# A change to a kernel

A Trainium2 kernel in raw Bass. Each change is traced through the code before it is run; then its result is given, and at the end why.

## The inputs

From the reference program:

~~~python
D_MODEL = 1024
BATCH = 1
SEQ = 512
DEPTH = 1
HEAD_DIM = 64
ATTN_HEADS = 8
ATTN_WIDTH = ATTN_HEADS * HEAD_DIM
ROPE_DIM = HEAD_DIM // 4
ROPE_THETA = 500000.0
DILATED_PATTERNS = ((128, 1), (512, 4), (2048, 16))
HG_HEADS = 4
HG_EXPAND = 128
HG_VDIM = 128
HG_KDIM = HG_HEADS * HG_EXPAND
HG_WIDTH = HG_HEADS * HG_VDIM
HG_CHUNK = 64
MIX_WIDTH = ATTN_WIDTH + HG_WIDTH
IN_SIZES = (ATTN_WIDTH, ATTN_WIDTH, ATTN_WIDTH, HG_KDIM, HG_KDIM, HG_WIDTH, HG_WIDTH)
IN_COLS = sum(IN_SIZES)
D_FF = 2816
EPS = 1e-6
NEG_INF = -1e30
DEPTH_2 = 2
N_HEADS = 8
N_KV = 2
HPG = N_HEADS // N_KV
ATTN_W = N_HEADS * HEAD_DIM
KV_W = N_KV * HEAD_DIM
CONV_CH = D_MODEL - ATTN_W
CONV_W = 3
D_MIX = ATTN_W + CONV_CH
CMP_BLOCK = 32
CMP_STRIDE = 16
CMP_HIDDEN = 256
SEL_BLOCK = 64
SEL_TOPN = 16
WINDOW = 512
WIN_QBLOCK = 128
SEL_QCHUNK = 64
N_EXPERTS = 8
TOP_K = 2
D_FF_EXPERT = 1408
N_DENSE = (DEPTH_2 + 1) // 2
N_MOE = DEPTH_2 // 2
ALPHA = (2 * DEPTH_2) ** 0.25
LN_EPS = 1e-5
def setup_inputs(seed=0):
    out = dict(first_inputs(seed))
    for name, value in second_inputs(seed + 1).items():
        if name != "x":
            out[name + "_2"] = value
    return out
def setup_inputs(seed=0):
    import zlib
    import numpy as np
    out = dict(_drawn_inputs(seed))
    spreads = {}
    factors = {'ffn1_norm': 3.188,
     'q_norm': 8.0,
     'k_norm': 8.0,
     'hg_out_norm': 4.497,
     'ffn2_norm': 5.525,
     'cmp_pos_2': 5.023,
     'cmp_b1_2': 8.0,
     'cmp_b2_2': 8.0}
    for name, (base, spread) in spreads.items():
        noise = np.random.default_rng([zlib.crc32(name.encode()), seed]).standard_normal(out[name].shape)
        drawn = base * np.exp(spread * noise) if base else spread * noise
        out[name] = jnp.asarray(drawn.astype(out[name].dtype))
    for name, factor in factors.items():
        out[name] = (out[name] * factor).astype(out[name].dtype)
    return out
~~~

## The kernel

This version passes the check below. Parts that the changes do not touch are left out, as marked.

~~~python
from contextlib import ExitStack
import numpy as np
import concourse.bass as bass
from concourse import mybir
F32 = mybir.dt.float32
F32R = mybir.dt.float32r
I32 = mybir.dt.int32
U32 = mybir.dt.uint32
ALU = mybir.AluOpType
ACT = mybir.ActivationFunctionType
AX = mybir.AxisListType
P = 128
S = 512
NT = S // P
D = 1024
KD = D // P
FF = 2816 // P
FF_PARTS = (12, 10)
HD = 64
# ... lines 20 to 29 left out
ALPHA = 4.0 ** 0.25
NE = 8
FE = 1408 // P
CAP = 160
WIDE = 256
TAIL = CAP - P
BLOCKS = -(-S // CAP)
# ... lines 37 to 44 left out
TILE = P * P // P
UPS = 12
NI = UPS + 6
# ... lines 48 to 51 left out
SLOT = 24 * TILE
ITEM = 16 * TILE
IDENT, ONES_D, ONES_H, ROT, HMASK, LESS_D = (P * i for i in range(6))
NCONST = 6 * P
def vector_columns():
    at, col = 0, {}
# ... lines 58 to 67 left out
def stream_plan():
    sizes, first = [], {}
    def stage(name, item_sizes):
# ... lines 71 to 73 left out
        for part, n in enumerate(FF_PARTS):
# ... lines 75 to 93 left out
def build(nc, t, out):
    sizes, first = stream_plan()
    with ExitStack() as ctx:
# ... lines 97 to 100 left out
        consts = sb("consts", [P, NCONST])
        vecs = sb("vecs", [P, NVEC])
        stack1 = ExitStack()
        xT = sb("xT", [P, KD, S], on=stack1)
        xh = sb("xh", [P, KD, S], F32R, on=stack1)
        xl = sb("xl", [P, KD, S], F32R, on=stack1)
        raw = sb("raw", [P, 2, SLOT], on=stack1)
        wh = sb("wh", [P, 2, SLOT], F32R, on=stack1)
        wl = sb("wl", [P, 2, SLOT], F32R, on=stack1)
        rstd = sb("rstd", [P, S], on=stack1)
        with ExitStack() as ffn_scope:
# ... lines 112 to 115 left out
            sq = sb("sq", [P, 4, S], on=ffn_scope)
            ssum = sb("ssum", [P, S], on=ffn_scope)
            scaled = sb("scaled", [P, 2, 2, S], on=ffn_scope)
# ... lines 119 to 169 left out
        with ExitStack() as moe:
# ... lines 171 to 194 left out
            pair = sb("pair", [P, 4, NT], on=moe)
# ... lines 196 to 213 left out
        ps = ctx.enter_context(nc.psum_tensor("ps", [P, 8, S], F32))
        ident = consts[:, IDENT:IDENT + P]
        def vec(name):
            at, n = VCOL[name]
            return vecs[:, at:at + n]
        raw_loaded = [sem("raw_loaded0"), sem("raw_loaded1")]
        hi_ready, lo_ready, item_done, evac_done = (sem(n) for n in ("hi_ready", "lo_ready", "item_done", "evac_done"))
        consts_loaded, vecs_loaded, stored = sem("consts_loaded"), sem("vecs_loaded"), sem("stored")
        x_loaded = [sem(f"x_loaded{i}") for i in range(KD)]
        raw_first, hi_first, lo_first = sem("raw_first"), sem("hi_first"), sem("lo_first")
# ... lines 224 to 226 left out
        x_hi, x_lo = sem("x_hi"), sem("x_lo")
        act_chain, dve_chain = sem("act_chain"), sem("dve_chain")
        n_sum, n_sq, n_stat, n_rstd, n_out, n_mean, n_ctr, n_bias = (sem(n) for n in (
            "n_sum", "n_sq", "n_stat", "n_rstd", "n_out", "n_mean", "n_ctr", "n_bias"))
        RMS = {"ffn1": 0, "mix": 1, "ffn2": 2}
        RMS_GAIN = {"ffn1": "ffn1_norm", "mix": "mix_norm", "ffn2": "ffn2_norm"}
# ... lines 233 to 240 stand in the diff
        for s in splits:
            split_base[s] = at
            at += 4 if s in ("mixed0", "mixed1", "mixed2") else KD
        block = ctx.enter_context(nc.Block())
        def by_part(ap, part):
            return ap.rearrange("p (m k c) -> p m k c", m=2, c=TILE)[:, :, 4 * part:4 * part + 4]
        def item_loop(eng, n0, count, step, peel_last=False, peel_first=False):
            pairs = count // 2
            lo = 1 if n0 == 0 or peel_first else 0
            hi = pairs - 1 if peel_last else pairs
            for j in range(2 * lo):
                step(n0 + j, (n0 + j) % 2, (n0 + j) // 2, j)
# ... lines 253 to 268 left out
        LATE_FIRST = (4, 5, 6, 7, 0, 1, 2, 3)
# ... lines 270 to 278 left out
        def flat(ap):
            return ap.rearrange("p a s -> p (a s)")
# ... lines 281 to 288 left out
        def pe_block1_mixer(pe):
# ... lines 290 to 403 left out
            def product(d):
# ... lines 405 to 413 left out
                for j in range(i + 2):
                    tiles = 2 if j <= i else 1
# ... lines 416 to 532 left out
            def square(c):
                if c >= 2:
                    act.wait_ge(q_normed, c - 1)
                if c % 2 == 0:
                    act.wait_ge(p_evac, c // 2 + 1)
                else:
                    act.wait_ge(evac_done, nq + c // 2 + 1)
                nc.scalar.activation(rnq[:, c % 2], pqk[:, c], ACT.Square).then_inc(q_sq, 1)
# ... lines 541 to 597 left out
            def copy(s):
                c, i = unit1(s)
                if s >= 4:
                    act.wait_ge(b_pv, s // 2 - 1)
                for g in range(2):
                    act.wait_ge(b_turned, 2 * s + g + 1)
                    nc.scalar.copy(pt1[:, (s // 2) % 2, 0:i + 1, g, s % 2],
                                   ps[:, 4 + g, 0:(i + 1) * P].rearrange("p (j q) -> p j q", q=P)).then_inc(b_copied, 1)
# ... lines 606 to 754 left out
        CACC, CSCORE, KEYS = 4, 4, 2
# ... lines 756 to 765 left out
        def pe_mixer(pe, l, mixed_early):
            n0, nb = first[f"cmp{l + 1}"], first[f"conv{l + 1}"]
            u0, t0 = STEPS1 + STEPS * l, NT * l
            def conv(q, lo, hi):
                n, m, bank = nb + q // 2, q % 2, q % 2
# ... lines 771 to 787 left out
            for j in range(4):
# ... lines 789 to 795 left out
                for hh in range(2):
                    for c in range(8):
                        cols = slice(c * 256 + hh * P, c * 256 + hh * P + P)
                        at = (8 * (j % 2) + c) * WIN
                        x2 = win[:, kv, at:at + WIDE]
                        dst = ps[:, CACC + 2 * kv + hh, 0:WIDE]
# ... lines 802 to 891 left out
        def act_mixer(act, chain, l):
            na, n0, nb = (first[f"{name}{l + 1}"] for name in ("in", "cmp", "conv"))
            base = split_base[f"mixed{l + 1}"]
# ... lines 895 to 902 stand in the diff
                    for kv in range(2):
                        act.wait_ge(d_window, 2 * l + kv + 1)
                        nc.scalar.copy(windows(kv)[:, :, 0], wnf.rearrange("p c g n -> p c (g n)")).then_inc(d_hi, 1)
                else:
                    act.wait_ge(item_done, n + 1)
                    dst = qh[:, 2 * j - 2:2 * j] if j < 3 else kh[:]
                    nc.scalar.copy(flat(dst), flat(ps[:, in_bank(l + 1, j):in_bank(l + 1, j) + 2])).then_inc(q_hi, 1)
            n = n0 - 1
            ahead(act_split, n, n % 2, n // 2, ITEM, 0, 1)
# ... lines 912 to 921 left out
            def conv_in(q):
                act.wait_ge(v_half, 6 * l + q // 2 + 1)
                nc.scalar.copy(cz[:, q // 2], ps[:, 0]).then_inc(v_u, 1)
            def half_split(n, h):
                act.wait_ge(raw_loaded[n % 2], (n // 2 + 1) * 16)
                act.wait_ge(item_done, n - 1)
# ... lines 928 to 943 left out
            def copy(s):
                t, i, b, c = unit_of(s)
                if s >= 4:
                    act.wait_ge(b_pv, u0 // 2 + s // 2 - 1)
                for g in range(2):
                    act.wait_ge(b_turned, 2 * (u0 + s) + g + 1)
                    nc.scalar.copy(pt2[:, (s // 2) % 2, 0:i + 1, g, s % 2],
                                   ps[:, 4 + g, 0:(i + 1) * P].rearrange("p (j q) -> p j q", q=P)).then_inc(b_copied, 1)
# ... lines 952 to 958 left out
            for s in range(STEPS + 4):
# ... lines 960 to 977 left out
                for c in range(4):
                    if s == chunk_end(8 + c) + 2:
                        act.wait_ge(v_conv, 4 * l + c + 1)
                        nc.scalar.copy(conv_part(wh, c), cy[:, c]).then_inc(x_hi, 1)
        def dve_mixer(dve, chain, l):
            na, n0, nb = (first[f"{name}{l + 1}"] for name in ("in", "cmp", "conv"))
            base = split_base[f"mixed{l + 1}"]
            u0, t0 = STEPS1 + STEPS * l, NT * l
# ... lines 986 to 994 stand in the diff
                    dve.wait_ge(tables2, 48 * (l + 1))
                    nc.vector.memset(win[:, :, 16 * WIN:].bitcast(F32), 0.0)
                    dve.wait_ge(item_done, n + 1)
                    for kv in range(2):
# ... lines 999 to 1001 left out
                        for g in range(2):
                            src = ps[g * HD:(g + 1) * HD, in_bank(l + 1, 0) + kv].rearrange("p (m c r) -> p c m r", c=8, r=2)
                            for par in range(2):
                                rows = slice(par * HD, par * HD + HD)
# ... lines 1006 to 1017 left out
                        nc.vector.tensor_tensor(lo, wnf.rearrange("p c g n -> p c (g n)"), hi.bitcast(F32),
                                                ALU.subtract).then_inc(d_lo, 1)
# ... lines 1020 to 1091 left out
            for g in range(2):
                src = ps[:, CSCORE + 2 * g:CSCORE + 2 * g + 2].rearrange("p b (i c x) -> p (b i) c x", i=2, c=4)
# ... lines 1094 to 1188 left out
        at = 0
# ... lines 1190 to 1193 left out
        iota, upper, ones, iota8, fold = (tab[n] for n in ("iota", "upper", "ones", "iota8", "fold"))
# ... lines 1195 to 1640 left out
                    nc.vector.tensor_tensor(sidx[:], nxt[:, 2], tab["shift"], ALU.add).then_inc(e_sidx, 1)
# ... lines 1642 to 1710 left out
        def _(sp):
# ... lines 1712 to 1714 left out
            def load_items(n0, count, size, source):
                def step(n, slot, half, j):
# ... lines 1717 to 1745 left out
        def act_split(n, slot, half, size):
# ... lines 1747 to 1750 left out
        def dve_split(n, slot, half, size):
            nc.vector.wait_ge(hi_ready, n + 1)
            nc.vector.tensor_tensor(wl[:, slot, 0:size], raw[:, slot, 0:size], wh[:, slot, 0:size].bitcast(F32),
                                    ALU.subtract).then_inc(lo_ready, 1)
        def ahead(split, n, slot, half, size, j, count):
            if isinstance(j, int) and j == count - 1:
                if n + 1 == len(sizes):
                    return
                size = sizes[n + 1]
            split(n + 1, 1 - slot, half + slot, size)
# ... lines 1761 to 1768 left out
        def _(pool):
            def sum_squares(name):
                at = 8 * RMS[name]
                pool.wait_ge(r_sq, at + 1)
                nc.gpsimd.tensor_copy(ssum[:], sq[:, 0]).then_inc(r_sum, 1)
                for c in range(1, KD):
                    pool.wait_ge(r_sq, at + c + 1)
                    pool.wait_ge(r_sum, at + c)
                    nc.gpsimd.tensor_tensor(ssum[:], ssum[:], sq[:, c % 4], ALU.add).then_inc(r_sum, 1)
# ... lines 1778 to 1780 left out
            pool.wait_ge(x_lo, split_base["mix"] + KD)
# ... lines 1782 to 1785 left out
            for c in range(8):
                pool.wait_ge(q_normed, c + 1)
                if c:
                    pool.wait_ge(q_done, c)
                for to, source in ((0, HD // 8), (HD // 8, 0), (HD, HD + HD // 8), (HD + HD // 8, HD)):
# ... lines 1791 to 1815 stand in the diff
                pool.dma_start(cmask[:], t["cmask"]).then_inc(tables2, 16)
                pool.dma_start(cmpw[:], t[f"cmpw{l}"]).then_inc(tables2, 16)
            sum_squares("ffn2")
            for l, name in enumerate(("ln_in", "ln2_0")):
                norm_sums(name, first[f"ffn{l + 2}_down1"] + 3)
                pool.wait_ge(x_lo, split_base[name] + KD)
# ... lines 1822 to 1831 left out
        def _(act):
            chain = Chain(act, act_chain)
            act.dma_start(vecs[:], t["vecs"]).then_inc(vecs_loaded, 16)
            for c in range(KD):
                act.dma_start(xT[:, c], t["xT"][:, c]).then_inc(x_loaded[c], 16)
            act.dma_start(consts[:], t["consts"]).then_inc(consts_loaded, 16)
            def rms_hi(name, c):
                nc.scalar.activation(xh[:, c], xT[:, c], ACT.Copy, scale=vec(RMS_GAIN[name])[:, c:c + 1]).then_inc(x_hi, 1)
            def rms_square(name, c, i=None):
# ... lines 1841 to 1843 left out
                elif at:
                    act.wait_ge(r_sum, at)
                nc.scalar.activation(sq[:, i % 4], xT[:, c], ACT.Square).then_inc(r_sq, 1)
            def rms_rstd(name):
                act.wait_ge(r_stat, RMS[name] + 1)
                chain.then(nc.scalar.activation(rstd[:], ps[:, 2], ACT.Ln, bias=EPS))
                nc.scalar.activation(rstd[:], rstd[:], ACT.Exp, scale=-0.5).then_inc(r_rstd, 1)
# ... lines 1851 to 1873 stand in the diff
                for part, count in enumerate(FF_PARTS):
# ... lines 1875 to 1881 stand in the diff
                            act.wait_ge(u_ready, j + (u0 + 1))
                            src = scaled[:, slot, 0]
                        else:
                            act.wait_ge(item_done, n + 1)
                            src = ps[:, 4 * slot]
                        nc.scalar.activation(silu_t[:, slot], src, ACT.Silu).then_inc(silu_ready, 1)
# ... lines 1888 to 1891 left out
                        dst = ah[:, j] if isinstance(j, int) else ah[:, bass.ds(j, 1)].rearrange("p o s -> p (o s)")
                        nc.scalar.copy(dst, gated[:, slot]).then_inc(hidden_hi, 1)
                    item_loop(act, n0, count, up, peel_last=True, peel_first=part == 0)
                    size = 2 * count * TILE
                    def down(n, slot, half, j):
                        ahead(act_split, n, slot, half, size, j, 4)
# ... lines 1898 to 1902 left out
                    if part:
                        for j in range(4):
                            n = first[f"{name}_down{part}"] + j
# ... lines 1906 to 1912 stand in the diff
                for j in range(4):
# ... lines 1914 to 1920 stand in the diff
                for c in range(4 * part, 4 * part + 4):
                    act.wait_ge(x_loaded[c], 16)
                    rms_hi("ffn1", c)
                    if c % 4 == 0:
                        act.wait_ge(raw_loaded[0] if part else raw_first, 16)
                        nc.scalar.copy(by_part(wh[:, 0, 0:ITEM], part), by_part(raw[:, 0, 0:ITEM], part)).then_inc(
                            hi_ready if part else hi_first, 1)
# ... lines 1928 to 1940 left out
            for j in range(4):
# ... lines 1942 to 1944 left out
                pair = LATE_FIRST[2 * j:2 * j + 2]
                if j == 3:
                    act.wait_ge(item_done, n + 1)
# ... lines 1948 to 1958 left out
            ffn("ffn2", FF, norm="ln_in")
            act_mixer(act, chain, 0)
            out_items(1, "ln1_0")
            ffn("ffn3", 2 * FF, norm="ln2_0")
# ... lines 1963 to 1966 left out
        def _(dve):
            chain = Chain(dve, dve_chain)
            def rms_lo(name, c, i=None):
# ... lines 1970 to 2009 stand in the diff
                                dve.wait_ge(r_rstd, RMS[name] + 1)
                            dve.wait_ge(item_done, n + 1)
                            nc.vector.tensor_tensor(scaled[:, slot, 0], ps[:, 4 * slot], rstd[:], ALU.mult).then_inc(u_ready, 1)
                            nc.vector.tensor_tensor(scaled[:, slot, 1], ps[:, 4 * slot + 1], rstd[:], ALU.mult).then_inc(evac_done, 1)
                            dve.wait_ge(silu_ready, u + 1)
                            dve.wait_ge(evac_done, n + 1)
                            nc.vector.tensor_tensor(gated[:, slot], silu_t[:, slot], scaled[:, slot, 1],
                                                    ALU.mult).then_inc(gated_ready, 1)
                            dve.wait_ge(gated_ready, u + 1)
                        else:
                            dve.wait_ge(silu_ready, u + 1)
                            if not (isinstance(u, int) and u < 2):
# ... lines 2022 to 2025 left out
                        if isinstance(j, int):
                            hi, lo = ah[:, j], al[:, j]
                        else:
                            hi, lo = (a[:, bass.ds(j, 1)].rearrange("p o s -> p (o s)") for a in (ah, al))
                        nc.vector.tensor_tensor(lo, gated[:, slot], hi.bitcast(F32),
                                                ALU.subtract).then_inc(hidden_lo, 1)
# ... lines 2032 to 2040 stand in the diff
                        if part and after:
                            dve.wait_ge(evac_done, n + 1)
                            for c in (2 * j, 2 * j + 1):
                                rms_lo(after, c)
                    if part:
# ... lines 2046 to 2048 left out
                        if norm_name:
                            norm(norm_name, n)
                    else:
                        item_loop(dve, first[f"{name}_down{part}"], 4, down, peel_last=True)
            def add_to_x(n, slot, j, old, new):
                dve.wait_ge(item_done, n + 1)
# ... lines 2055 to 2074 stand in the diff
            for part in range(2):
                for c in range(4 * part, 4 * part + 4):
                    rms_lo("ffn1", c)
                    if c % 4 == 0:
                        dve.wait_ge(hi_ready if part else hi_first, 1)
                        nc.vector.tensor_tensor(by_part(wl[:, 0, 0:ITEM], part), by_part(raw[:, 0, 0:ITEM], part),
                                                by_part(wh[:, 0, 0:ITEM].bitcast(F32), part), ALU.subtract).then_inc(
                                                    lo_ready if part else lo_first, 1)
            ffn("ffn1", 0, 1.0, 0.5, "mix")
            for j in range(8):
# ... lines 2085 to 2095 left out
                dve.wait_ge(item_done, n + 1)
                if j < 6:
                    dst = (hf, hq, hg)[j // 2][:, 2 * (j % 2):2 * (j % 2) + 2]
                    nc.vector.tensor_tensor(dst, ps[:, 4 * slot:4 * slot + 2], rstd[:].unsqueeze(1).to_broadcast([P, 2, S]),
                                            ALU.mult).then_inc(evac_done, 1)
                else:
                    nc.vector.tensor_tensor(itok[:, j - 6], ps[:, 4 * slot:4 * slot + 2].rearrange("p a (b c) -> p (a b) c", b=2),
                                            rtok[:].unsqueeze(2).to_broadcast([P, NT, 256]), ALU.mult).then_inc(evac_done, 1)
# ... lines 2104 to 2117 left out
            ffn("ffn3", 2 * FF, ALPHA, 1.0, norm_name="ln2_0")
# ... lines 2119 to 2122 left out
        def _(pe):
            def split_product(dst, hi_w, lo_w, hi_x, lo_x, k, last_k):
                nc.tensor.matmul(dst, hi_w, hi_x, start=(k == 0), stop=False)
                nc.tensor.matmul(dst, hi_w, lo_x, start=False, stop=False)
                return nc.tensor.matmul(dst, lo_w, hi_x, start=False, stop=(k == last_k))
            def wait_item(n):
                pe.wait_ge(lo_ready, n + 1)
# ... lines 2130 to 2153 stand in the diff
                nc.tensor.matmul(ps[:, 2], consts[:, ONES_D:ONES_D + P], ssum[:], start=True, stop=True).then_inc(r_stat, 1)
            def columns(stage, count, chunks, hi_x, lo_x, ready, base, order=None, rms=None, norm=None):
# ... lines 2156 to 2164 stand in the diff
                        for m in range(2):
                            tile = slice((m * chunks + k) * TILE, (m * chunks + k + 1) * TILE)
                            mm = split_product(ps[:, 4 * slot + m], wh[:, slot, tile], wl[:, slot, tile],
# ... lines 2168 to 2179 stand in the diff
                    if last and norm:
                        norm_end(norm, n)
                item_loop(pe, first[stage], count, step, peel_first=True)
            def mixed_products(l, n, units):
                slot, bank = n % 2, 4 * ((n - first[f"out{l}"]) % 2)
                for m, i, k in units:
                    if n == first[f"out{l}"] and m == 0:
                        if k >= 4:
                            pe.wait_ge(x_lo, split_base[f"mixed{l}"] + i + 1)
                        if k == 0:
                            pe.wait_ge(o_lo, NT * l)
                    hi_x, lo_x = (conv_part(wh, k - 4), conv_part(wl, k - 4)) if k >= 4 else (qh[:, k], ql[:, k])
# ... lines 2192 to 2195 left out
            def mixed_early(l, s):
                n = first[f"out{l}"]
                if s == EARLY[0][0]:
                    pe.wait_ge(lo_ready, n + 1)
# ... lines 2200 to 2203 left out
            def mixed_columns(l, norm):
                for j in range(4):
                    n = first[f"out{l}"] + j
                    if j == 0:
                        mixed_products(l, n, first_units[EARLY[-1][2]:]).then_inc(item_done, 1)
                        continue
# ... lines 2210 to 2218 stand in the diff
            def in_columns(l, norm):
# ... lines 2220 to 2232 stand in the diff
            def tokens(n, width):
                slot = n % 2
                wait_item(n)
                for tt in range(NT):
                    if width == 256:
                        dst = ps[:, 4 * slot + tt // 2, (tt % 2) * 256:(tt % 2) * 256 + 256]
                    else:
                        dst = ps[:, 4 * slot + tt, 0:width]
                    tok = slice(tt * P, (tt + 1) * P)
                    for k in range(KD):
                        cols = slice(k * width, (k + 1) * width)
# ... lines 2244 to 2246 left out
                mm.then_inc(item_done, 1)
            def ffn(name, split, ups, norm=None):
                for part, count in enumerate(FF_PARTS):
                    columns(f"{name}_up{part}", count, KD, xh, xl, x_lo, split_base[split],
                            order=LATE_FIRST if name == "ffn2" and part == 0 else None,
# ... lines 2252 to 2284 left out
def expert_layout(wg, wu, wd):
# ... lines 2286 to 2288 left out
        cols = slice(starts[grp], starts[grp + 1])
# ... lines 2290 to 2293 left out
    order = [[starts[2 * j + b] + HD * g + c for b in range(2) for c in range(HD)] for j in range(3) for g in range(4 if j < 2 else 3)]
# ... lines 2295 to 2298 left out
def shape_constants():
    p = np.arange(P)[:, None]
    q = np.arange(P)[None, :]
    consts = np.zeros((P, NCONST), np.float32)
# ... lines 2303 to 2306 left out
    half = HD // 8
# ... lines 2308 to 2312 left out
    count = (dist <= 128) * 1 + (dist % 4 == 0) * 1 + (dist % 16 == 0) * 1
    count = np.where(dist >= 0, count, 0)
# ... lines 2315 to 2341 left out
        at, n = VCOL[name]
# ... lines 2343 to 2419 left out
~~~

## The check

Each version is built for the chip and then run in the instruction-level simulator with its race detector on. The run must end, and the outputs must be finite and agree with the reference within bounds. A version can fail by a data race, a semaphore race, a deadlock, NaN or inf, wrong values, a read of memory that it has not written, or a refusal by the build. The simulator fills memory that was never written with NaN and refuses most reads of bytes that still belong to an earlier tile.

## Change 1, to the kernel above

~~~diff
--- before.py
+++ after.py
@@ -233,8 +233,15 @@
         LN = {"ln_in": 0, "ln1_0": 1, "ln2_0": 2, "ln1_1": 3}
         LN_AFFINE = {"ln_in": ("ln_in_g", "ln_in_b"), "ln1_0": ("ln1_g0", "ln1_b0"), "ln2_0": ("ln2_g0", "ln2_b0"),
                      "ln1_1": ("ln1_g1", "ln1_b1")}
-        LN_SUMS, LN_SQUARES = 10, 9
-        squares_of = [sq[:, c] for c in range(4)] + [scaled[:, c // 2, c % 2] for c in range(4)]
+        LN_SUMS, LN_SQUARES = 7, 6
+        LN_PE = {"mean": 1, "half": 2, "rest": 3, "seven": 4}
+        LN_VEC = {"shift": 1, "six": 5, "rest": 6, "squares": 8, "centre": 10}
+        square_pairs = [sq[:, 0:2], sq[:, 2:4], scaled[:, 0]]
+        square_six, square_seven = scaled[:, 1, 0], scaled[:, 1, 1]
+        def pe_step(i, step):
+            return 4 * i + LN_PE[step]
+        def vec_step(i, step, k=0):
+            return 16 * i + LN_VEC[step] + k
         part_sum, part_square, mean_square = ssum, gated[:, 0], gated[:, 1]
         splits = ["ffn1", "mix", "mixed0", "ffn2", "ln_in", "mixed1", "ln1_0", "ln2_0", "mixed2", "tok"]
         split_base, at = {}, 0
@@ -895,8 +902,6 @@
             u0, t0 = STEPS1 + STEPS * l, NT * l
             for j in range(4):
                 n = na + j
-                if j == 0:
-                    ahead(act_split, n, n % 2, n // 2, ITEM, j, 4)
                 if j < 3:
                     act_split(n + 2, n % 2, (n + 2) // 2, sizes[n + 2])
                 if j == 0:
@@ -986,9 +991,7 @@
             taps = vec(f"conv{l}")
             for j in range(4):
                 n = na + j
-                if j == 0:
-                    ahead(dve_split, n, n % 2, n // 2, ITEM, j, 4)
-                else:
+                if j:
                     if j < 3:
                         dve_split(n + 2, n % 2, (n + 2) // 2, sizes[n + 2])
                 if j == 0:
@@ -1791,25 +1794,21 @@
                     pool.dma_start(turned[to:to + HD // 8], pqk[source:source + HD // 8, c]).then_inc(q_turned, 16)
             def norm_sums(name, n):
                 i = LN[name]
-                for c in range(6):
-                    pool.wait_ge(evac_done, n - 2 + c // 2)
-                    if c == 0:
-                        ins = nc.gpsimd.tensor_copy(part_sum[:], xT[:, 0])
-                    else:
-                        pool.wait_ge(n_sum, LN_SUMS * i + c)
-                        ins = nc.gpsimd.tensor_tensor(part_sum[:], part_sum[:], xT[:, c], ALU.add)
-                    ins.then_inc(n_sum, 1)
-                for c in range(4):
-                    pool.wait_ge(n_sq, LN_SQUARES * i + c + 1)
-                    if c == 0:
-                        ins = nc.gpsimd.tensor_copy(part_square, squares_of[0])
-                    else:
-                        pool.wait_ge(n_sum, LN_SUMS * i + 6 + c)
-                        ins = nc.gpsimd.tensor_tensor(part_square, part_square, squares_of[c], ALU.add)
-                    ins.then_inc(n_sum, 1)
+                pool.wait_ge(evac_done, n - 2)
+                nc.gpsimd.tensor_tensor(part_sum[:], xT[:, 0], xT[:, 1], ALU.add).then_inc(n_sum, 1)
+                pool.wait_ge(evac_done, n - 1)
+                for c in (2, 3):
+                    pool.wait_ge(n_sum, LN_SUMS * i + c - 1)
+                    nc.gpsimd.tensor_tensor(part_sum[:], part_sum[:], xT[:, c], ALU.add).then_inc(n_sum, 1)
+                pool.wait_ge(n_sq, LN_SQUARES * i + 1)
+                nc.gpsimd.tensor_tensor(part_square, square_pairs[0][:, 0], square_pairs[0][:, 1], ALU.add).then_inc(n_sum, 1)
+                for c in (2, 3, 4):
+                    pool.wait_ge(n_sq, LN_SQUARES * i + c // 2 + 1)
+                    pool.wait_ge(n_sum, LN_SUMS * i + c + 2)
+                    nc.gpsimd.tensor_tensor(part_square, part_square, square_pairs[c // 2][:, c % 2], ALU.add).then_inc(n_sum, 1)
             def norm_bias(name):
+                pool.wait_ge(x_lo, split_base[name] + KD)
                 for c in range(KD):
-                    pool.wait_ge(x_lo, split_base[name] + c + 1)
                     nc.gpsimd.tensor_scalar(xT[:, c], xT[:, c], vec(LN_AFFINE[name][1])[:, c:c + 1], None, ALU.add).then_inc(n_bias, 1)
             def mixer_tables(l):
                 pool.dma_start(mask2[:], t["mask2"]).then_inc(tables2, 16)
@@ -1851,23 +1850,33 @@
             def norm_stats(name, n):
                 i = LN[name]
                 act.preload_act_table_set(LN_EXP)
-                for c in range(KD):
-                    if c < 6:
-                        act.wait_ge(n_ctr, 2 * KD * i + c + 1)
-                    else:
-                        act.wait_ge(evac_done, n + 1)
-                    nc.scalar.activation(squares_of[c], xT[:, c], ACT.Square).then_inc(n_sq, 1)
-                act.wait_ge(n_mean, 2 * i + 2)
+                for pair in range(3):
+                    act.wait_ge(n_ctr, vec_step(i, "shift", pair))
+                    nc.scalar.activation(flat(square_pairs[pair]), flat(xT[:, 2 * pair:2 * pair + 2]), ACT.Square).then_inc(n_sq, 1)
+                act.wait_ge(n_ctr, vec_step(i, "six"))
+                nc.scalar.activation(square_six, xT[:, 6], ACT.Square).then_inc(n_sq, 1)
+                act.wait_ge(evac_done, n + 1)
+                nc.scalar.activation(square_seven, xT[:, 7], ACT.Square).then_inc(n_sq, 1)
+                act.wait_ge(n_mean, pe_step(i, "rest"))
                 nc.scalar.activation(mean_square, ps[:, 3], ACT.Square, scale=float(KD) ** 0.5).then_inc(n_sq, 1)
                 act.wait_ge(n_stat, i + 1)
                 chain.then(nc.scalar.activation(rstd[:], ps[:, 6], ACT.Ln, bias=LN_EPS))
                 nc.scalar.activation(rstd[:], rstd[:], ACT.Exp, scale=-0.5).then_inc(n_rstd, 1)
-            def norm_hi(name):
+            def second_cast(n, h):
+                act.wait_ge(raw_loaded[n % 2], (n // 2 + 1) * 16)
+                act.wait_ge(item_done, n - 1)
+                cols = slice(h * (ITEM // 2), (h + 1) * (ITEM // 2))
+                ins = nc.scalar.copy(wh[:, n % 2, cols], raw[:, n % 2, cols])
+                if h:
+                    ins.then_inc(hi_ready, 1)
+            def norm_hi(name, n):
                 i, b = LN[name], vec(LN_AFFINE[name][1])
                 for k in range(KD):
                     act.wait_ge(n_out, KD * i + k + 1)
                     if name in split_base:
                         nc.scalar.activation(xh[:, k], xT[:, k], ACT.Identity, bias=b[:, k:k + 1]).then_inc(x_hi, 1)
+                        if k in (3, 5):
+                            second_cast(n + 2, (k - 3) // 2)
                     else:
                         nc.scalar.activation(xT[:, k], xT[:, k], ACT.Identity, bias=b[:, k:k + 1]).then_inc(n_bias, 1)
             def ffn(name, ups, after=None, norm=None):
@@ -1875,7 +1884,8 @@
                     n0 = first[f"{name}_up{part}"]
                     u0 = ups + (FF_PARTS[0] if part else 0)
                     def up(n, slot, half, j):
-                        ahead(act_split, n, slot, half, ITEM, j, count)
+                        if not (name == "ffn3" and part == 0 and isinstance(j, int) and j == 0):
+                            ahead(act_split, n, slot, half, ITEM, j, count)
                         if name in RMS:
                             if isinstance(j, int) and j == 0 and part == 0:
                                 rms_rstd(name)
@@ -1906,7 +1916,7 @@
                             down(n, n % 2, n // 2, j)
                         if norm:
                             norm_stats(norm, n)
-                            norm_hi(norm)
+                            norm_hi(norm, n)
                     else:
                         item_loop(act, first[f"{name}_down{part}"], 4, down, peel_last=True)
             def out_items(l, norm):
@@ -1914,7 +1924,7 @@
                     n = first[f"out{l}"] + j
                     ahead(act_split, n, n % 2, n // 2, ITEM, j, 4)
                 norm_stats(norm, n)
-                norm_hi(norm)
+                norm_hi(norm, n)
             act.preload_act_table_set(LN_EXP)
             act.wait_ge(vecs_loaded, 16)
             for part in range(2):
@@ -1970,40 +1980,74 @@
                 dve.wait_ge(x_hi, split_base[name] + (c if i is None else i) + 1)
                 nc.vector.scalar_tensor_tensor(xl[:, c], xT[:, c], vec(RMS_GAIN[name])[:, c:c + 1], xh[:, c].bitcast(F32),
                                                ALU.mult, ALU.subtract).then_inc(x_lo, 1)
-            def norm_shift(name, old):
-                i = LN[name]
-                dve.wait_ge(n_mean, 2 * i + 1)
-                for c in range(KD):
-                    by = -float(KD) / 6.0 / (1.0 if c < 6 else old)
-                    nc.vector.scalar_tensor_tensor(xT[:, c], ps[:, 2], by, xT[:, c], ALU.mult, ALU.add).then_inc(n_ctr, 1)
-                dve.wait_ge(n_ctr, 2 * KD * i + KD)
+            def norm_last(name, n, bank, old, new):
+                i, x6, x7 = LN[name], xT[:, 6], xT[:, 7]
+                dve.wait_ge(n_mean, pe_step(i, "mean"))
+                for pair in range(4):
+                    by = -float(KD) / 4.0 / (old if pair == 3 else 1.0)
+                    x2 = xT[:, 2 * pair:2 * pair + 2]
+                    nc.vector.scalar_tensor_tensor(x2, ps[:, 2].unsqueeze(1).to_broadcast([P, 2, S]), by, x2, ALU.mult,
+                                                   ALU.add).then_inc(n_ctr, 1)
+                dve.wait_ge(n_mean, pe_step(i, "half"))
+                dve.wait_ge(n_ctr, vec_step(i, "shift", 3))
+                add_chunks(x6, ps[:, bank], old, new).then_inc(n_ctr, 1)
+                if n + 1 < len(sizes):
+                    dve_split(n + 1, (n + 1) % 2, (n + 1) // 2, sizes[n + 1])
+                nc.vector.tensor_tensor(part_sum[:], xT[:, 4], xT[:, 5], ALU.add).then_inc(n_ctr, 1)
+                dve.wait_ge(n_ctr, vec_step(i, "rest"))
+                nc.vector.tensor_tensor(part_sum[:], part_sum[:], x6, ALU.add).then_inc(n_ctr, 1)
+                dve.wait_ge(item_done, n + 1)
+                add_chunks(x7, ps[:, bank + 1], old, new).then_inc(evac_done, 1)
+                five = square_pairs[2][:, 1]
+                dve.wait_ge(n_sq, LN_SQUARES * i + 4)
+                nc.vector.tensor_tensor(five, five, square_six, ALU.add).then_inc(n_ctr, 1)
+                dve.wait_ge(n_ctr, vec_step(i, "squares"))
+                dve.wait_ge(n_sq, LN_SQUARES * i + 5)
+                nc.vector.tensor_tensor(five, five, square_seven, ALU.add).then_inc(n_ctr, 1)
             def norm(name, n):
                 i, (g, b) = LN[name], LN_AFFINE[name]
-                dve.wait_ge(evac_done, n + 1)
-                dve.wait_ge(n_mean, 2 * i + 2)
+                split = name in split_base
+                def centre(k):
+                    nc.vector.tensor_tensor(xT[:, k], xT[:, k], ps[:, 3], ALU.subtract).then_inc(n_ctr, 1)
+                def out(k):
+                    if k < KD - 1:
+                        dve.wait_ge(n_ctr, vec_step(i, "centre", k))
+                        src = xT[:, k]
+                    else:
+                        dve.wait_ge(n_mean, pe_step(i, "seven"))
+                        src = ps[:, 7]
+                    nc.vector.scalar_tensor_tensor(xT[:, k], src, vec(g)[:, k:k + 1], rstd[:], ALU.mult, ALU.mult).then_inc(n_out, 1)
+                def low(k):
+                    if split:
+                        dve.wait_ge(x_hi, split_base[name] + k + 1)
+                        nc.vector.scalar_tensor_tensor(xl[:, k], xT[:, k], vec(b)[:, k:k + 1], xh[:, k].bitcast(F32), ALU.add,
+                                                       ALU.subtract).then_inc(x_lo, 1)
+                dve.wait_ge(n_mean, pe_step(i, "rest"))
                 dve.wait_ge(n_sq, LN_SQUARES * (i + 1))
-                for k in range(KD):
-                    nc.vector.tensor_tensor(xT[:, k], xT[:, k], ps[:, 3], ALU.subtract).then_inc(n_ctr, 1)
-                dve.wait_ge(n_ctr, 2 * KD * (i + 1))
+                for k in range(4):
+                    centre(k)
                 dve.wait_ge(n_rstd, i + 1)
-                def low(k):
-                    dve.wait_ge(x_hi, split_base[name] + k + 1)
-                    nc.vector.scalar_tensor_tensor(xl[:, k], xT[:, k], vec(b)[:, k:k + 1], xh[:, k].bitcast(F32), ALU.add,
-                                                   ALU.subtract).then_inc(x_lo, 1)
-                split = name in split_base
-                for k in range(KD):
-                    nc.vector.scalar_tensor_tensor(xT[:, k], xT[:, k], vec(g)[:, k:k + 1], rstd[:], ALU.mult,
-                                                   ALU.mult).then_inc(n_out, 1)
-                    if split and k >= 1:
-                        low(k - 1)
+                out(0)
+                for k in range(1, KD):
+                    out(k)
+                    low(k - 1)
+                    if 2 <= k < 5:
+                        centre(k + 2)
+                low(KD - 1)
                 if split:
-                    low(KD - 1)
+                    m = n + 2
+                    for h in range(2):
+                        dve.wait_ge(hi_ready, m + 1)
+                        cols = slice(h * (ITEM // 2), (h + 1) * (ITEM // 2))
+                        nc.vector.tensor_tensor(wl[:, m % 2, cols], raw[:, m % 2, cols], wh[:, m % 2, cols].bitcast(F32),
+                                                ALU.subtract).then_inc(lo_ready if h else lo_first, 1)
             def ffn(name, ups, old, new, after=None, norm_name=None):
                 for part, count in enumerate(FF_PARTS):
                     n0 = first[f"{name}_up{part}"]
                     u0 = ups + (FF_PARTS[0] if part else 0)
                     def up(n, slot, half, j):
-                        ahead(dve_split, n, slot, half, ITEM, j, count)
+                        if not (name == "ffn3" and part == 0 and isinstance(j, int) and j == 0):
+                            ahead(dve_split, n, slot, half, ITEM, j, count)
                         u = j + u0
                         if name in RMS:
                             if isinstance(j, int) and j == 0 and part == 0:
@@ -2032,9 +2076,10 @@
                     item_loop(dve, n0, count, up, peel_last=True, peel_first=part == 0)
                     size = 2 * count * TILE
                     def down(n, slot, half, j):
+                        if part and norm_name and j == 3:
+                            norm_last(norm_name, n, 4 * slot, 1.0, new)
+                            return
                         ahead(dve_split, n, slot, half, size, j, 4)
-                        if part and norm_name and j == 3:
-                            norm_shift(norm_name, 1.0)
                         if part == 0 and name == "ffn3":
                             dve.wait_ge(n_bias, KD * 2)
                         add_to_x(n, slot, j, old if part == 0 else 1.0, new)
@@ -2055,20 +2100,21 @@
                 x2 = xT[:, 2 * j:2 * j + 2] if isinstance(j, int) else xT[:, bass.ds(j * 2, 2)]
                 x2 = x2.rearrange("p c s -> p (c s)")
                 new2 = ps[:, 4 * slot:4 * slot + 2].rearrange("p c s -> p (c s)")
+                add_chunks(x2, new2, old, new).then_inc(evac_done, 1)
+            def add_chunks(x, more, old, new):
                 if old == 1.0:
-                    ins = nc.vector.scalar_tensor_tensor(x2, new2, new, x2, ALU.mult, ALU.add)
-                else:
-                    assert new == 1.0
-                    ins = nc.vector.scalar_tensor_tensor(x2, x2, old, new2, ALU.mult, ALU.add)
-                ins.then_inc(evac_done, 1)
+                    return nc.vector.scalar_tensor_tensor(x, more, new, x, ALU.mult, ALU.add)
+                assert new == 1.0
+                return nc.vector.scalar_tensor_tensor(x, x, old, more, ALU.mult, ALU.add)
             def out_items(l, norm_name):
                 for j in range(4):
                     n = first[f"out{l}"] + j
+                    if j == 3:
+                        norm_last(norm_name, n, 4 * (j % 2), ALPHA, 1.0)
+                        continue
                     ahead(dve_split, n, n % 2, n // 2, ITEM, j, 4)
                     if j == 0:
                         dve.wait_ge(n_bias, KD * (2 * l - 1))
-                    if j == 3:
-                        norm_shift(norm_name, ALPHA)
                     add_to_x(n, j % 2, j, ALPHA, 1.0)
                 norm(norm_name, n)
             dve.wait_ge(vecs_loaded, 16)
@@ -2130,24 +2176,34 @@
                 if not (isinstance(n, int) and n < 2):
                     pe.wait_ge(evac_done, n - 1)
             def norm_middle(name):
-                pe.wait_ge(n_sum, LN_SUMS * LN[name] + 6)
+                pe.wait_ge(n_sum, LN_SUMS * LN[name] + 3)
                 nc.tensor.matmul(ps[:, 2], consts[:, ONES_D:ONES_D + P], part_sum[:], start=True, stop=True).then_inc(n_mean, 1)
             def norm_end(name, n):
-                i, ones = LN[name], consts[:, ONES_D:ONES_D + P]
-                def square(c):
-                    pe.wait_ge(n_sq, LN_SQUARES * i + c + 1)
-                    nc.tensor.matmul(ps[:, 6], ones, squares_of[c], start=(c == 4), stop=False)
-                square(4)
-                square(5)
+                i = LN[name]
+                ones, less = (consts[:, at:at + P] for at in (ONES_D, LESS_D))
+                pe.wait_ge(n_ctr, vec_step(i, "rest", 1))
+                nc.tensor.matmul(ps[:, 3], ones, part_sum[:], start=True, stop=False)
                 pe.wait_ge(evac_done, n + 1)
-                nc.tensor.matmul(ps[:, 3], ones, xT[:, 6], start=True, stop=False)
                 nc.tensor.matmul(ps[:, 3], ones, xT[:, 7], start=False, stop=True).then_inc(n_mean, 1)
                 pe.wait_ge(n_sum, LN_SUMS * (i + 1))
-                nc.tensor.matmul(ps[:, 6], ones, part_square, start=False, stop=False)
-                square(6)
-                square(7)
+                nc.tensor.matmul(ps[:, 6], ones, part_square, start=True, stop=False)
+                pe.wait_ge(n_ctr, vec_step(i, "squares", 1))
+                nc.tensor.matmul(ps[:, 6], ones, square_pairs[2][:, 1], start=False, stop=False)
                 pe.wait_ge(n_sq, LN_SQUARES * (i + 1))
-                nc.tensor.matmul(ps[:, 6], consts[:, LESS_D:LESS_D + P], mean_square, start=False, stop=True).then_inc(n_stat, 1)
+                nc.tensor.matmul(ps[:, 6], less, mean_square, start=False, stop=True).then_inc(n_stat, 1)
+                nc.tensor.matmul(ps[:, 7], ident, xT[:, 7], start=True, stop=False)
+                nc.tensor.matmul(ps[:, 7], less, part_sum[:], start=False, stop=False)
+                nc.tensor.matmul(ps[:, 7], less, xT[:, 7], start=False, stop=True).then_inc(n_mean, 1)
+            def halves_product(dst, w_hi, w_lo, k, ready):
+                i, last = k, k == KD - 1
+                pe.wait_ge(x_hi, ready)
+                for m in range(2):
+                    nc.tensor.matmul(dst[m], w_hi[m], xh[:, k], start=(i == 0), stop=False)
+                    nc.tensor.matmul(dst[m], w_lo[m], xh[:, k], start=False, stop=False)
+                pe.wait_ge(x_lo, ready)
+                for m in range(2):
+                    mm = nc.tensor.matmul(dst[m], w_hi[m], xl[:, k], start=False, stop=last)
+                return mm
             def rms_stat(name):
                 pe.wait_ge(r_sum, 8 * RMS[name] + 8)
                 pe.wait_ge(consts_loaded, 16)
@@ -2156,9 +2212,19 @@
                 order = order or range(chunks)
                 def step(n, slot, half, j):
                     eager = isinstance(j, int) and j == 0
-                    if not (eager and stage == "ffn1_up0"):
+                    after_norm = stage == "ffn3_up0"
+                    second = after_norm and isinstance(j, int) and j == 1
+                    if second:
+                        pe.wait_ge(lo_first, LN["ln1_0"] + 2)
+                        pe.wait_ge(evac_done, n - 1)
+                    elif not (eager and stage == "ffn1_up0"):
                         wait_item(n)
-                    for i, k in enumerate(order) if eager else ():
+                    if eager and after_norm:
+                        for k in range(KD):
+                            tiles = [slice((m * KD + k) * TILE, (m * KD + k + 1) * TILE) for m in range(2)]
+                            mm = halves_product([ps[:, 4 * slot + m] for m in range(2)], [wh[:, slot, tile] for tile in tiles],
+                                                [wl[:, slot, tile] for tile in tiles], k, base + k + 1)
+                    for i, k in enumerate(order) if eager and not after_norm else ():
                         if stage == "ffn1_up0" and k % 4 == 0:
                             pe.wait_ge(lo_ready if k else lo_first, 1)
                         pe.wait_ge(ready, base + i + 1)
@@ -2168,12 +2234,16 @@
                                                hi_x[:, k], lo_x[:, k], i, chunks - 1)
                     last = isinstance(j, int) and j == count - 1
                     for m in range(2) if not eager else ():
-                        if m and last and norm:
+                        if last and norm and m == 0:
                             norm_middle(norm)
+                        if second and m:
+                            pe.wait_ge(lo_ready, n + 1)
                         for k in range(chunks):
                             tile = slice((m * chunks + k) * TILE, (m * chunks + k + 1) * TILE)
                             mm = split_product(ps[:, 4 * slot + m], wh[:, slot, tile], wl[:, slot, tile],
                                                hi_x[:, k], lo_x[:, k], k, chunks - 1)
+                        if last and norm and m == 0:
+                            mm.then_inc(n_mean, 1)
                     mm.then_inc(item_done, 1)
                     if eager and rms:
                         rms_stat(rms)
@@ -2210,9 +2280,11 @@
                     wait_item(n)
                     for m in range(2):
                         order = [(m, i, k) for i, k in enumerate(MIXED_ORDER)]
-                        if j == 3 and m == 1:
+                        if j == 3 and m == 0:
                             norm_middle(norm)
                         mm = mixed_products(l, n, order)
+                        if j == 3 and m == 0:
+                            mm.then_inc(n_mean, 1)
                     mm.then_inc(item_done, 1)
                     if j == 3:
                         norm_end(norm, n)
@@ -2220,13 +2292,17 @@
                 for j in range(4):
                     n = first[f"in{l}"] + j
                     slot, bank = n % 2, in_bank(l, j)
-                    pe.wait_ge(lo_ready, n + 1)
+                    pe.wait_ge(lo_first, LN[norm] + 2) if j == 1 else pe.wait_ge(lo_ready, n + 1)
                     if j < 2:
                         pe.wait_ge(evac_done, n - 1)
-                    units = [(k, m) for k in range(KD) for m in range(2)] if j == 0 else [(k, m) for m in range(2) for k in range(KD)]
-                    for k, m in units:
-                        if j == 0:
-                            pe.wait_ge(x_lo, split_base[norm] + k + 1)
+                    if j == 0:
+                        for k in range(KD):
+                            tiles = [slice((m * KD + k) * TILE, (m * KD + k + 1) * TILE) for m in range(2)]
+                            mm = halves_product([ps[:, bank + m] for m in range(2)], [wh[:, slot, tile] for tile in tiles],
+                                                [wl[:, slot, tile] for tile in tiles], k, split_base[norm] + k + 1)
+                    for m, k in ((m, k) for m in range(2) for k in range(KD)) if j else ():
+                        if j == 1 and m == 1 and k == 0:
+                            pe.wait_ge(lo_ready, n + 1)
                         tile = slice((m * KD + k) * TILE, (m * KD + k + 1) * TILE)
                         mm = split_product(ps[:, bank + m], wh[:, slot, tile], wl[:, slot, tile], xh[:, k], xl[:, k], k, KD - 1)
                     mm.then_inc(item_done, 1)
~~~

### Trace

1. Hunks in order.
- Constants: `LN_SUMS, LN_SQUARES = 7, 6`; `pe_step` is 4i+(1..4) on `n_mean`; `vec_step` is 16i+(1, 5, 6, 8, 10) on `n_ctr`; squares go to `sq` pairs and `scaled`.
- `act_mixer`/`dve_mixer`: the j==0 `ahead` split of item na+1 is gone.
- Pool `norm_sums`: sums only `xT` chunks 0..3 into `part_sum`, and squares 0..4 into `part_square`. `norm_bias` has one wait.
- ACT: paired squares, `second_cast` in two halves, and the `ffn3` j==0 split skipped.
- DVE: `norm_last` replaces `norm_shift` and the last add. `norm` gets interleaved centring and a half-wise low split using `lo_first`.
- PE: `norm_middle` moves before m=0, m=0 increments `n_mean`, `norm_end` adds bank 7, and `halves_product` is used for the first item after a norm, with `lo_first` waits for the second.

2. Do the counts agree? `n_ctr` per norm: four shifts (1..4), six (5), two rest (6, 7), two squares (8, 9), then centre 0..3 (10..13) and centre(4..6) inside `if 2 <= k < 5` (14..16). Total 16. `n_mean`: middle 1, m=0 end 2, bank 3 end 3, bank 7 end 4. `n_sq`: three pairs, six (4), seven (5), `mean_square` (6). `n_sum`: 1, 2, 3, then 4..7, and the waits `i*7 + c + 2` for c=2, 3, 4 give 4, 5, 6. All match.

3. Is the arithmetic right? The sum over four chunks divided by 1024, times `-KD/4 = -2`, is minus the mean of the 512 values. Chunks 0..3 then total zero. `part_sum` is rewritten as x4+x5+x6, so bank 3 with x7 holds the mean of all. Pair 3 is shifted by the amount over `old`, then scaled by `old` in `add_chunks`. Bank 7 is x7 minus the mean, if `LESS_D` is -1/D, which the `mean_square` use with scale sqrt(8) also needs. Squares: Pool covers 0..4, and DVE covers 5+6+7 in `square_pairs[2][:, 1]`. The values hold.

4. Is the new `second_cast` ordered? With norm item n, it casts item n+2 into slot n%2 and waits `item_done` n+1, so item n has left that slot. Its inc of `hi_ready` comes only with h=1. DVE waits `hi_ready, m + 1` for both halves. The earlier item n+1 was split by ACT at down j=3 and by DVE in `norm_last`, so the semaphores climb in order. `lo_first`: one from ffn1, then 2, 3, 4 for `ln_in`, `ln1_0`, `ln2_0`, and PE waits `LN + 2` = 2, 3, 4. The skipped `ahead` at `ffn3` j==0 and the removed mixer splits are exactly these items. No duplicate and no gap appear.

5. Can it deadlock? PE needs `n_sum` 3 before m=0, and Pool needs `evac_done` n-1, given by item n-2. DVE needs `n_mean` 1, then 2 after m=0, and `hi_ready` n+2, for which ACT needs only `item_done` n and the load. DVE then adds x7 after `item_done` n+1, releasing PE's bank 3. `mean_square` needs `n_mean` 3, and bank 6 needs `n_sq` 6. No cycle among the printed waits.

6. PSUM banks. DVE reads `ps[:, bank]` after `n_mean` half, while PE writes bank+1: separate banks. ACT reads bank 3 for `mean_square`; DVE reads bank 3 only after `n_sq` 6. ACT reads bank 6 while PE writes bank 7. `out(7)` waits `seven`. Clean.

7. Who orders the chunks that `norm_last` shifts? The first DVE lines are `dve.wait_ge(n_mean, pe_step(i, "mean"))` and four in-place `scalar_tensor_tensor` on `xT[:, 2*pair:2*pair+2]`. Take n as item j=3. Pairs 0 and 1 were written by items n-3 and n-2, `evac_done` n-2 and n-1. Pair 2 (chunks 4, 5) was written by `add_to_x` at j=2, which brings `evac_done` to n. Does any wait before the shift observe n? Through `n_mean` the chain is PE `norm_middle`, its `n_sum` +3, and Pool's `pool.wait_ge(evac_done, n - 2)` and `pool.wait_ge(evac_done, n - 1)`. PE's own item wait is `pe.wait_ge(evac_done, n - 1)` plus `lo_ready` n+1, and that split was issued before the j=2 add. Neither reaches n.

8. Was it covered before? The removed Pool loop waited `evac_done, n - 2 + c // 2`, which is n for c = 4, 5, and `n_mean` carried that to DVE. Removing chunks 4 and 5 from the Pool sum removed that wait, while the shift still reads and rewrites them. DVE itself has no wait between: `norm_last` returns before `ahead`, so even `hi_ready` comes later. The write of the j=2 add and the read by shift pair 2 are separated only by shifts 0 and 1 on the same queue.

9. Does queue order suffice? The Trainium skill's Vector engine page says the DRAIN does not make a same-engine read-after-write safe without a semaphore, though it measured one intervening op as removing the stale read. Physically two ops stand between, so values would likely be right. By semaphores alone, the pair is unordered. The surrounding code waits even across several intervening DVE ops: `dve.wait_ge(n_ctr, vec_step(i, "centre", k))` stands with other ops between, and `vec_step(i, "shift", 3)` covers all of x4..x6. That matches a race detector that demands an observed completion.

10. Remaining same-engine pairs. x4+x5 follows the shift 3 wait. `part_sum` rewritten follows `rest`, and Pool and PE are finished with it by `n_mean`. `five` waits `n_sq` 4, then `squares`. x7 is added after shift 3. Centres follow `n_mean` rest, which PE issues after `n_ctr` 7. Each `out` waits its own centre. `norm_bias` follows all `x_lo`. `halves_product` waits `x_hi` then `x_lo` and opens each bank once. These are closed.

11. Operand legality: each new DVE op has one PSUM tensor at most, the broadcast `ps[:, 2]` is a read, and Pool touches SBUF only.

12. Weighing. Counts, values and deadlock order hold. One hole remains, on every norm: shift pair 2 over `xT[:, 4:6]` against the add of item n-1, whose only covering wait left with the Pool loop. The forecast is a reported data race at the first norm, `ln_in`. The remaining doubt is whether the detector accepts DVE order with two ops between.

Verdict before the run: it fails with a data race (chance of passing: 27 in 100).

### Result

The version failed with a data race.

~~~text
RaceCondition: Single-core race (core 0)
READ(xT) without proper synchronization with prior op WRITE(xT) which is DVE instruction #578, but this READ is only synchronized with DVE instructions through #577.
Prior Instruction I-4649 : DVE TensorScalarPtr wait:S[item_done]>=81 out=[dt.float32@xT_set+2048:[[4096, 128], [1, 1024]]] in=[dt.float32@ps_set:[[4096, 128], [1, 1024]], 0.5, dt.float32@xT_set+2048:[[4096, 128], [1, 1024]]] op0=AluOpType.mult reverse0=False op1=AluOpType.add reverse1=False apply_transpose=False is_tensor_scalar_addr=False is_scalar_tensor_tensor=True is_tensor_tensor_scan=False negate_second_output=False  update:S[evac_done]++1
Current Instruction I-4653 : DVE TensorScalarPtr out=[dt.float32@xT_set+2048:[[4096, 128], [1, 1024]]] in=[dt.float32@ps_set+1024:[[4096, 128], [0, 2], [1, 512]], -2, dt.float32@xT_set+2048:[[4096, 128], [1, 1024]]] op0=AluOpType.mult reverse0=False op1=AluOpType.add reverse1=False apply_transpose=False is_tensor_scalar_addr=False is_scalar_tensor_tensor=True is_tensor_tensor_scan=False negate_second_output=False  update:S[n_ctr]++1
~~~

## Trying a fix

Steps 7 and 8 found this fault. DVE #578 is the j=2 add into `xT[:, 4:6]`, in the message `xT_set+2048`. The current instruction, scale -2, is shift pair 2, synchronized only through #577. The shift must observe `evac_done` n, and `norm_last` serves both callers.

~~~diff
--- before.py
+++ after.py
@@ -1984,4 +1984,5 @@
                 i, x6, x7 = LN[name], xT[:, 6], xT[:, 7]
                 dve.wait_ge(n_mean, pe_step(i, "mean"))
+                dve.wait_ge(evac_done, n)
                 for pair in range(4):
                     by = -float(KD) / 4.0 / (old if pair == 3 else 1.0)
~~~

Item n-1's add brings `evac_done` to n, so the new wait covers its write of chunks 4 and 5 before shift pair 2, for all four norms. That add stands earlier in DVE's own stream and needs nothing later, so no deadlock or changed count follows. The remaining risk is a second fault that the first race hid, in the half-wise splits, bank 7 or left-out lines; the printed orders look closed. Chance of passing: 77 in 100.

The patched version passed the check.

The run confirms that the wait closes the reported race and that no second fault stops this check; the patched version was not run on a chip. The patch cures the fault with slightly more order than needed: standing before the loop, the wait also holds shift pairs 0 and 1, which touch other chunks. Both callers share the line, and the printed code shows no other place to mend.

## Why change 1 failed

The rule is the check's: a DVE read of what an earlier DVE instruction wrote needs a wait or an explicit drain that covers that write, and queue order does not count as one. Before the change, Pool's wait `n - 2 + c // 2` for c = 4 and 5 protected these lines, carried to DVE through `n_sum`, PE and `n_mean`.

On a chip, shifts 0 and 1, of 1024 elements each, stand between the pair. The Trainium skill's Vector engine page measured one intervening DVE op as removing the stale read, so only the checker likely objects (not run).

The trace in hindsight. Steps 7 and 8 decided it. Recounted: `n_ctr` 4+1+2+2+4+3 = 16, `n_mean` 4, `n_sq` 6, `n_sum` 1+2+1+3 = 7, `lo_first` 2, 3, 4. Two sentences are too broad, and neither changes the verdict. Step 8 says that DVE has no wait between the add and the shift, but `dve.wait_ge(n_mean, pe_step(i, "mean"))` stands there and, as step 7 found, does not reach `evac_done` n. Step 10 says that each `out` waits its own centre, but `out(7)` has no centre and waits `seven`, as step 6 says. The message settles step 12's doubt: the detector does not accept DVE order with two ops between. The factor 0.5 fits step 12's first norm, `ln_in`. The patched version's pass supports steps 5, 6 and 10 in the simulator. Step 3 rested on the left-out value of `LESS_D`, marked by its "if".

To carry over. When a reduction on another engine is narrowed to fewer chunks, list the waits its removed trips carried, and check that each later in-place op on the dropped chunks, even on the engine that wrote them, still has a wait reaching that write.
